# A change to a kernel

A Trainium2 kernel in raw Bass. Each change is traced through the code before it is run; then its result is given, and at the end why.

## The inputs

From the reference program:

~~~python
D_MODEL = 1024
BATCH = 1
SEQ = 256
DEPTH = 2
GRID_W = 64
CTX_LEN = 256
N_EVEN = (DEPTH + 1) // 2
N_ODD = DEPTH // 2
EPS = 1e-6
ROPE_HEAD_DIM = 64
ROPE_FREQS = ROPE_HEAD_DIM // 4
ROPE_BASE = 10000.0
SC_WIDTH = D_MODEL // 2
DA_HEADS = 4
DA_HEAD_DIM = ROPE_HEAD_DIM
DA_V_DIM = 2 * DA_HEAD_DIM
DA_QK_WIDTH = DA_HEADS * 2 * DA_HEAD_DIM
DA_WIDTH = DA_HEADS * DA_V_DIM
Q_BLOCK = 128
EVEN_SPLITS = (SC_WIDTH, 2 * SC_WIDTH, 3 * SC_WIDTH, 3 * SC_WIDTH + DA_QK_WIDTH, 3 * SC_WIDTH + 2 * DA_QK_WIDTH)
EVEN_IN = 3 * SC_WIDTH + 2 * DA_QK_WIDTH + DA_WIDTH
EVEN_OUT = SC_WIDTH + DA_WIDTH
POOL_WINDOWS = (2, 4, 8, 16)
POOL_RADII = tuple(w // 2 for w in POOL_WINDOWS)
POOL_GROUPS = 4
POOL_WIDTH = D_MODEL // 2
POOL_GROUP_DIM = POOL_WIDTH // POOL_GROUPS
RET_HEADS = 4
RET_QK_DIM = ROPE_HEAD_DIM
RET_V_DIM = 2 * RET_QK_DIM
RET_QK_WIDTH = RET_HEADS * RET_QK_DIM
RET_WIDTH = RET_HEADS * RET_V_DIM
RET_CHUNK = 128
ODD_OUT = POOL_WIDTH + RET_WIDTH
TOP_K = 4
def setup_inputs(seed=0):
    out = dict(first_inputs(seed))
    for name, value in second_inputs(seed + 1).items():
        if name != "x":
            out[name + "_2"] = value
    return out
def setup_inputs(seed=0):
    import zlib
    import numpy as np
    out = dict(_drawn_inputs(seed))
    spreads = {}
    factors = {'da_q_norm': 5.52,
     'da_k_norm': 4.811,
     'da_lq1': 7.666,
     'da_lk1': 8.0,
     'da_lq2': 6.449,
     'da_lk2': 8.0,
     'da_subln_g': 2.728,
     'pool_scale': 3.641,
     'ret_gn_g': 6.269,
     'ffn_conv_b': 8.0,
     'g_post_mix_2': 2.937,
     'attn_norm_w_2': 2.945,
     'hgrn_lb_2': 3.703,
     'hgrn_norm_w_2': 6.402,
     'g_post_ffn_2': 4.393,
     'b_router_2': 4.231,
     'b_gu_2': 8.0,
     'b_down_2': 8.0}
    for name, (base, spread) in spreads.items():
        noise = np.random.default_rng([zlib.crc32(name.encode()), seed]).standard_normal(out[name].shape)
        drawn = base * np.exp(spread * noise) if base else spread * noise
        out[name] = __import__('jax').numpy.asarray(drawn.astype(out[name].dtype))
    for name, factor in factors.items():
        out[name] = (out[name] * factor).astype(out[name].dtype)
    return out
~~~

## The kernel

This version passes the check below. Parts that the changes do not touch are left out, as marked.

~~~python
from contextlib import ExitStack
import numpy as np
import concourse.bass as bass
from concourse import mybir
ALU = mybir.AluOpType
ACT = mybir.ActivationFunctionType
AX = mybir.AxisListType
F32 = mybir.dt.float32
I32 = mybir.dt.int32
P = 128
D = 1024
DC = D // P
S = 256
T2 = 512
FFN = 2816
FC = FFN // P
EPS = 1e-6
LAM0 = 0.2
NE = 32
# ... lines 20 to 25 stand in the diff
HC = 32
VEC = [("cin", 16), ("c2", 8), ("mod_b0", 48), ("n1_0", 8), ("n2_0", 8), ("scw", 12), ("qg", 1), ("kg", 1),
       ("lq1", 1), ("lk1", 1), ("lq2", 1), ("lk2", 1), ("subln", 1), ("hlb", 8),
       ("mod_b1", 48), ("mod_b2", 48), ("n1_1", 8), ("n2_1", 8),
       ("pscale", 4), ("decf", 4), ("decb", 4), ("gng", 1),
       ("fcw_0", 66), ("fcw_1", 66), ("fcb_0", 22), ("fcb_1", 22),
       ("gpm", 8), ("gqm", 8), ("anw", 4), ("hnw", 4), ("gpf", 8), ("gqf", 8),
       ("bgu", 512), ("bdn", 256)]
TAB = [("ones", 256), ("eps", 1), ("ident", 128), ("bd64", 128), ("rot", 128), ("cos", 256), ("sin", 256),
       ("tri", 128), ("hmask", 128), ("rbase", 256), ("iota", 2 * CAP), ("bidx", MAXB + 1),
       ("hreset", 256), ("fold4", NE), ("fold", 64)]
LATE = [("lncnt", 512), ("invc", 1024)]
def offsets(spec):
    at, out = 0, {}
    for name, n in spec:
        out[name] = (at, n)
        at += n
    return out, at
VOFF, NV = offsets(VEC)
TOFF, NT = offsets(TAB)
VLATE, TLATE = VOFF["mod_b1"][0], TOFF["tri"][0]
def tables():
    t = {}
    p = np.arange(P)
    t["ident"] = np.eye(P)
    t["ones"] = np.ones((P, 2 * P))
# ... lines 52 to 74 left out
    t["iota"] = np.broadcast_to(np.arange(2 * CAP) % CAP, (P, 2 * CAP))
    t["bidx"] = np.broadcast_to(np.arange(MAXB + 1), (P, MAXB + 1))
# ... lines 77 to 80 left out
    return [np.ascontiguousarray(np.concatenate([np.asarray(t[n], np.float32).reshape(P, w) for n, w in spec], axis=1))
            for spec in (TAB, LATE)]
def program(nc, xin, vec, tab, late, brouter, mod_w, ev_w_in, ev_w_out, od_w_in, od_w_out, pool_w,
            ffn_w_up, ffn_w_down, w_ada, w_in2, w_out2, w_router, w_gu, w_down, out):
    with ExitStack() as ctx:
        def sb(name, shape, dt=F32):
# ... lines 87 to 96 stand in the diff
        modv = sb("modv", [P, 3, 48, 2])
        gsc = sb("gsc", [P, 6, DC, 2])
        cs = sb("cs", [P, DC, 32])
        sel = sb("sel", [P, 64])
        sm = sb("sm", [P, 128])
        brow = sb("brow", [1, NE])
        rows = sb("rows", [P, 2, 256])
        topi = sb("topi", [P, 8], mybir.dt.uint32)
        wr = sb("wr", [P, DC, NE])
        itab = rows.rearrange("p a b -> p (a b)")[:, 0:3 * (MAXB + 1)].bitcast(I32).rearrange("p (r b) -> p r b", r=3)
        bank = [ctx.enter_context(nc.psum_tensor(f"bank{i}", [P, 512], F32)) for i in range(8)]
        def V(name, a=0, b=None):
            at, n = VOFF[name]
            return vecs[:, at + a:at + (n if b is None else b)]
        def V1(name, i=0):
            return V(name, i, i + 1)
        def C(name, a=0, b=None):
            at, n = TOFF[name]
            return tabs[:, at + a:at + (n if b is None else b)]
        ident, ones, bd64, rotm = C("ident"), C("ones", 0, P), C("bd64"), C("rot")
        def late_row(i):
            return xT[:, i, S:T2]
# ... lines 119 to 131 left out
        w_full = [sem(f"w_full{i}") for i in range(RING)]
        w_used = sem("w_used")
        names = {}
        def G(name):
            if name not in names:
                names[name] = sem(name)
            return names[name]
# ... lines 139 to 142 left out
        places = []
        ring_now = [RING]
        ring_use = [[0, -1] for _ in range(RING)]
        def place():
            i = min(range(ring_now[0]), key=lambda i: ring_use[i][1])
            uses, last = ring_use[i]
            ring_use[i] = [uses + 1, len(places)]
            places.append((i, uses, last))
            return i, uses
        def full(eng, key):
            b, n = turn[key]
            eng.wait_ge(bank_full[b], n + 1)
            return bank[b]
# ... lines 156 to 158 left out
        def release(ins, key):
            ins.then_inc(bank_free[turn[key][0]], 1)
# ... lines 161 to 195 left out
        AM = [half(41), half(47)]
        ST = [[big[:, 21 + n // 4, P * (n % 4):P * (n % 4) + P] for n in range(8)],
# ... lines 198 to 200 left out
            q0 = 64 * (hs[0] % 2)
            return tiles[q0:q0 + 64, hs[0] // 2:hs[0] // 2 + len(hs), P * qt:P * qt + P]
        def a2_turned(c):
            return (0, 1, 2, 3) if c < 2 else (0, 1, 4, 5)
        def a2_stat(u):
# ... lines 206 to 215 stand in the diff
        GL = big[:, 6, :]
        LI = big[:, 7, :]
        SI = big[:, 8, :]
        AV = big[:, 9, :]
        AC = big[:, 10, :]
# ... lines 221 to 228 stand in the diff
        posn = big[:, 13, 0:64].rearrange("p (t e) -> p t e", t=2)
        gate = big[:, 13, 64:128].rearrange("p (t e) -> p t e", t=2)
        offt = big[:, 13, 128:128 + MAXB + 1]
        lg = big[:, 13, 192:256].rearrange("p (t e) -> p t e", t=2)
        lr = big[:, 13, 256:320].rearrange("p (t e) -> p t e", t=2)
        msk = big[:, 13, 320:384].rearrange("p (t e) -> p t e", t=2)
        cum = big[:, 13, 384:416]
# ... lines 236 to 244 stand in the diff
                for i in range(4)]
        WSUM = [wring[:, NARROW + 2 + i, :].rearrange("p (t k n) -> p t k n", t=4, k=4) for i in range(2)]
        PART = [[wring[:, NARROW + 4, 768 * i + S * x:768 * i + S * x + S] for x in range(3)] for i in range(2)]
        COUT = [tmp[:, 4:6, :], big[:, 22:24, :]]
        PRODUCTS = {}
        order = 0
        for i in range(NPAIR + 1):
            for name in (("first", "t4", "t2", "t1", "b21", "t3") if i == 0 else
                         ("first", "b22", "t2", "t1", "b21", "t3", "t4")):
# ... lines 254 to 257 left out
        def pair_banks(i, half):
            return [bank[4 * (i % 2) + x][:, 0:half] for x in range(4)]
        PAIR_SLOT = {}
        SUMMED = [(0, 5)] + [(1, part) for part in range(5)] + [(2, 1), (2, 2)]
        at_half = [wring[:, NARROW + i // 2, D * (i % 2):D * (i % 2) + D] for i in range(10)]
        MODW = at_half[0:3]
        LATEW, LATE_SUM = [wring[:, 9, 0:D], wring[:, 9, D:], wring[:, 10, 0:D]], [wring[:, 11, 0:D], wring[:, 11, D:]]
        ACC = [at_half[6:8], at_half[3:5], at_half[5:7], at_half[7:8], at_half[8:9], at_half[9:10],
# ... lines 266 to 272 left out
        MOE = {}
# ... lines 274 to 277 left out
        def _(pe):
            pending = [0]
            def mm(o, l, r, start, stop, inc=None):
                ins = pe.matmul(o, l, r, start=start, stop=stop, skip_group_check=True)
                if inc is not None:
                    ins.then_inc(inc, 1)
                elif pending[0]:
                    ins.then_inc(w_used, 1)
                    pending[0] -= 1
                return ins
            def claim(key, b=None):
                if b is None:
# ... lines 290 to 295 left out
                return bank[b], bank_full[b]
            def slot(src):
                stream.append(src)
                i, uses = place()
                pe.wait_ge(w_full[i], 16 * (uses + 1))
                return wring[:, i, :]
            def done():
                pending[0] += 1
            def stat(key, mat, srcs, waits):
                bk, fl = claim(key)
                for i, s in enumerate(srcs):
                    waits(i)
                    last = i == len(srcs) - 1
                    mm(bk[:, 0:s.shape[-1]], mat, s, i == 0, last, fl if last else None)
            def norm(n):
                T = NORM[n][2]
                stat(("stat", n), ones, [hT[:, c, 0:T] for c in range(DC)],
# ... lines 313 to 324 left out
            def modulation(m, part):
                w = (mod_w[0], mod_w[1], w_ada[0])[m].rearrange("(p t) n -> p t n", t=8)
                bk, fl = claim(("mr", m, part), 7)
                for s in range(4):
                    ws = slot((w[:, 2 * s:2 * s + 2, D * part:D * part + D], 2048)).rearrange("p (k n) -> p k n", k=2)
# ... lines 330 to 335 left out
            def reduce(m, part):
                i = SUMMED.index((m, part))
                ws = ACC[i]
# ... lines 339 to 354 left out
            def project(keys, src, n, T, wait=True, first=0, tok0=0):
                ws = slot(src).rearrange("p (k n) -> p k n", k=8)
# ... lines 357 to 364 left out
            def project_rows(tag, w, c0, n, tiles, cols=range(2)):
                for s in cols:
                    ws = slot(colsrc(w, c0 + 256 * s)).rearrange("p (k n) -> p k n", k=8)
# ... lines 368 to 374 left out
            def contract(tag, w, srcs, T, waits, behind=None, between=None):
                ng = (len(srcs) + 7) // 8
                for pair in range(4):
                    b2 = [claim((tag, 2 * pair + cc)) for cc in range(2)]
                    for g in range(ng):
                        k0, k1 = 8 * g, min(8 * g + 8, len(srcs))
                        ws = slot(colsrc(w, 256 * pair, 256, k0, k1)).rearrange("p (k n) -> p k n", n=256)
# ... lines 382 to 393 left out
            def ffn_seven(l, T):
                n, half = 1 + 2 * l, T // 2
                norm(n)
                own = {}
# ... lines 398 to 538 left out
            def fill(u, held):
                ws = held.rearrange("p (k n) -> p k n", k=8)
# ... lines 541 to 566 left out
            for h in range(4):
                stat(("os", h), ones, [hT[:, h, :]], lambda i: pe.wait_ge(G("o_squared"), h + 1))
# ... lines 569 to 617 left out
            ws = slot((pool_w[0].rearrange("g c d -> c g d"), 512))
# ... lines 619 to 658 left out
            def a_pv(pair):
# ... lines 660 to 663 left out
                for i in range(len(hs)):
                    for kt in range(qt + 1):
                        for u, (bk, fl) in zip(pair, bks):
                            h = A2[u][1][i]
                            q0 = 64 * (h % 2)
                            at = P * (i * (qt + 1) + kt)
# ... lines 670 to 678 left out
            def hgrn_in(h):
# ... lines 680 to 684 left out
                for g in range(4):
                    bk, fl = claim(("dl", h, g))
                    ns = [n for n in (g, g + 4) if n < 7]
                    for n in ns:
                        mm(bk[:, P * (n // 4):P * (n // 4) + P],
# ... lines 690 to 692 left out
            def hgrn_out(h):
# ... lines 694 to 696 left out
                for tt in range(2):
                    mm(bk[:, P * tt:P * tt + P], IR[tt][:, P * h:P * h + P], AM[h % 2][:, P * tt:P * tt + P],
                       tt == 0, False)
                for n in range(1, 8):
                    mm(bk[:, HC * n:HC * n + HC], ST[h % 2][n], QE[h][:, HC * n:HC * n + HC],
# ... lines 702 to 731 left out
            for h in range(4):
                stat(("or2", h), ones, [hT[:, 4 + h, 0:S]], lambda i: freed(pe, ("or", h)))
            contract("wo2", w_out2[0], CAT2, S, lambda k: pe.wait_ge(G("cat2"), k + 1))
            stat("post", ones, [hT[:, c, 0:S] for c in range(DC)], lambda c: freed(pe, ("wo2", c)))
# ... lines 736 to 738 left out
            for i in range(4):
                for q in range(4):
                    ins = mm(bk[NE * q:NE * q + NE, P * i:P * i + P], V("bgu")[:, 4 * q + i::16], ident, i == 0, i == 3)
            ins.then_inc(fl, 1)
            bk, fl = claim("bd")
            for i in range(2):
                for r in range(4):
                    ins = mm(bk[NE * r:NE * r + NE, P * i:P * i + P], V("bdn")[:, 2 * r + i::8], ident, i == 0, i == 1)
# ... lines 747 to 750 left out
            for k in range(DC):
                s = k % 4
                hwait(5, k)
                mm(bk[NE * s:NE * s + NE, 0:S], wr[:, k, :], hT[:, k, 0:S], k < 4, k >= 4, fl if k == DC - 1 else None)
            freed(pe, "lp")
            for tt in range(2):
                bk, fl = claim(("lg", tt))
                mm(bk[:, 0:NE], LP[:, P * tt:P * tt + P], C("fold4"), True, False)
                mm(bk[:, 0:NE], ones[0:1, :], brow[0:1, :], False, True, fl)
            def turn_h2(tt):
                for g in range(2):
                    bk, fl = claim(("h2", tt, g), 6 + g)
                    for i in range(4):
                        ins = pe.transpose(bk[:, P * i:P * i + P], hT[:, 4 * g + i, P * tt:P * tt + P], ident)
# ... lines 765 to 768 left out
            for tt in range(2):
                bk, fl = claim(("rank", tt))
                mm(bk[:, 0:NE], C("tri"), msk[:, tt, :], True, tt == 0, fl if tt == 0 else None)
                if tt:
                    mm(bk[:, 0:NE], ones, msk[:, 0, :], False, True, fl)
            bk, fl = claim("count")
            for tt in range(2):
                mm(bk[:, 0:NE], ones, msk[:, tt, :], tt == 0, tt == 1, fl if tt else None)
# ... lines 777 to 783 stand in the diff
                for r in range(4):
                    ins = mm(bk[NE * r:NE * r + NE, P * tt:P * tt + P], gate[:, tt, :], ident, tt == 0, tt == 1)
            ins.then_inc(fl, 1)
            base = len(stream)
# ... lines 788 to 796 stand in the diff
                if inc is not None:
                    ins.then_inc(inc, 1)
            def halves(bk, i):
                return bk[CAP * i:CAP * i + CAP, :]
            def kchunk(x, k):
                at = P * (k % 4) + CAP * (k // 4)
                return x[:, at:at + CAP]
            def gather(sels, inc):
                pe.wait_ge(G("m_sel"), sels)
# ... lines 806 to 812 stand in the diff
                    ins = pe.transpose(dst[:, P * c:P * c + P], src[:, P * c:P * c + P], ident)
                ins.then_inc(inc, 1)
            def turn_act(hf):
                for c in (2 * hf, 2 * hf + 1):
                    at = 256 * (c // 2) + c % 2
                    ins = pe.transpose(bank[6 + c // 2][:, P * c:P * c + P], AV[:, at:at + 255:2], ident)
                    if c % 2:
                        ins.then_inc(G("m_at"), 1)
            def token_ids(sels, inc):
                pe.wait_ge(G("m_sel"), sels)
                for tt in range(2):
                    xmm(bank[7][0:1, 0:CAP], IDS[:, tt:tt + 1], SEL[:, tt, :], tt == 0, tt == 1,
                        G("m_rows") if tt else inc)
            def bias():
# ... lines 827 to 835 stand in the diff
                            inc = G("m_glu") if q == 1 else G("m_lin")
                        elif t < 7 and q == 3:
                            inc = G("moe_used")
                        elif t == 0 and q == 0:
                            inc = first
                        xmm(halves(bank[4 + q // 2], q % 2), kchunk(XG, t), ws[:, T2 * q:T2 * q + T2], False, t == 7, inc)
            def down(e, n, ss=range(4)):
                for s in ss:
                    if s < 2:
                        pe.wait_ge(G("m_ac"), 2 * n + s - 1)
                    ws = wslot(GUC + s, e).rearrange("p (j n) -> p j n", j=2)
                    for j in range(2):
                        k = 2 * s + j
                        for i in range(2):
                            last = j == 1 and i == 1
                            xmm(halves(bank[6], i), kchunk(AC, k), ws[:, j, T2 * i:T2 * i + T2], k == 0, k == 7,
                                (G("m_y") if s == 3 else G("moe_used")) if last else None)
            def scatter(inc=None, halfway=None):
                for c4 in range(4):
                    if c4 == 2 and halfway:
                        halfway()
                    for i in range(2):
                        c = 4 * i + c4
                        xmm(bank[c // 2][:, S * (c % 2):S * (c % 2) + S],
                            YK[CAP * i:CAP * i + CAP, P * c4:P * c4 + P], SGT[CAP * i:CAP * i + CAP, :],
# ... lines 861 to 866 left out
            nblk = pe.value_load(itab[0:1, 2, MAXB:MAXB + 1], min_val=NE, max_val=MAXB - 1)
            pe.wait_ge(G("m_rows_out"), 1)
            flip(bank[7], XS, 4, G("m_x"))
# ... lines 870 to 872 left out
            gate_up(range(8), 0)
            gather(2, G("moe_used"))
# ... lines 875 to 877 left out
            for i in range(2):
                for r in range(4):
                    of = slice(NE * r, NE * r + NE)
                    xmm(accs[r][:, S * i:S * i + S], BD[of, P * i:P * i + P], GT[of, :], i == 0, True)
# ... lines 882 to 884 left out
            flip(bank[7], XS, 4, G("m_x"))
# ... lines 886 to 888 left out
            pe.wait_ge(G("m_oh"), 2)
            bias()
            down(0, 1, range(2))
            token_ids(3, None)
            down(0, 1, range(2, 4))
# ... lines 894 to 903 stand in the diff
                    pe.wait_ge(G("m_oh"), b + 2)
                    pe.wait_ge(G("m_lin_in"), b + 1)
                pe.wait_ge(G("m_yk"), b)
                scatter(None, banks_read)
                bias()
# ... lines 909 to 915 left out
            flip(bank[7], SGS.rearrange("p t s -> p (t s)"), 2, G("m_gt"))
# ... lines 917 to 920 left out
            for n, c in enumerate((0, 1, 2, 3, 6, 7, 4, 5)):
# ... lines 922 to 925 left out
                mm(bank[4][:, 0:S], ones, hT[:, c, 0:S], n == 0, n == DC - 1, G("fin_stat") if n == DC - 1 else None)
        @block.scalar
        def _(act):
            chain = [0]
            def link(ins):
                chain[0] += 1
                ins.then_inc(G("act_chain"), 1)
                act.wait_ge(G("act_chain"), chain[0])
            def A(o, i, f, **kw):
                return act.activation(o, i, f, **kw)
            def rstd(key, o, n, width):
                bk = full(act, key)
                r = A(o, bk[:, 0:width], ACT.Ln, scale=1.0 / n, bias=C("eps"))
# ... lines 939 to 943 left out
            def norm_root(n, ready):
# ... lines 945 to 947 left out
                for c in range(DC):
                    ready(c)
                    A(hT[:, c, 0:T], xT[:, c, 0:T], ACT.Square).then_inc(G("x_squared"), 1)
# ... lines 951 to 967 left out
            def ffn_seven(l, T):
                half = T // 2
                for i in range(NPAIR + 1):
                    if i < NPAIR:
                        act.wait_ge(G(f"st_prod{l}"), PRODUCTS[i, "first"])
                        if i >= 2:
                            act.wait_ge(G(f"st_c22{l}"), i - 1)
                        A(PART[i % 2][0][:, 0:half], pair_banks(i, half)[0], ACT.Copy).then_inc(G(f"st_p1{l}"), 1)
# ... lines 976 to 985 left out
                    if i < NPAIR:
# ... lines 987 to 992 left out
                        A(COUT[i % 2][:, 0, 0:half], pair_banks(i, half)[0], ACT.Copy).then_inc(G(f"st_c11{l}"), 1)
# ... lines 994 to 1090 left out
            act.dma_start(xT[:, 2:DC, S:T2], late.rearrange("p (k s) -> p k s", s=S)).then_inc(G("late_loaded"), 16)
            link(A(sm[:, 24:32], vecs[:, VOFF["decf"][0]:VOFF["decf"][0] + 8], ACT.Exp))
            link(A(sm[:, 24:32], sm[:, 24:32], ACT.Copy, scale=-1.0))
            def decay(h):
# ... lines 1095 to 1099 left out
                A(EXPB, DISTB, ACT.Exp, scale=sm[:, 28 + h:29 + h]).then_inc(G("decays"), 1)
# ... lines 1101 to 1133 left out
            A(sm[:, 32:36], sm[:, 32:36], ACT.Sigmoid).then_inc(G("lb"), 1)
# ... lines 1135 to 1164 left out
            def a_exp(u):
                qt, hs = A2[u]
                w = P * (qt + 1)
                st = a2_stat(u)
                act.wait_ge(G("a_max"), u + 1)
                for i in range(len(hs)):
                    ins = A(tmp[:, u % 4, w * i:w * i + w], tmp[:, u % 4, w * i:w * i + w], ACT.Exp,
                            bias=st[:, i:i + 1], accum_out=st[:, 4 + i:5 + i])
                ins.then_inc(G("a_exp"), 1)
            def a_copy(u):
# ... lines 1175 to 1177 left out
                release(A(tmp[:, 4 + u % 2, :], bk[:, :], ACT.Copy), ("apt", u))
            def a_take(u):
# ... lines 1180 to 1183 left out
                A(a2_heads(OA_ALL, u), o, ACT.Copy)
                release(A(a2_heads(hT[:, :, S:T2], u), o, ACT.Square), ("ao", u))
            def copy_kdt(h):
# ... lines 1187 to 1189 left out
                release(A(KDT[h % 2], bk[:, 0:S], ACT.Copy), ("kdt", h))
            def take_or(h):
                bk = full(act, ("or", h))
                A(OR[h], bk[:, 0:S], ACT.Copy)
# ... lines 1194 to 1229 left out
            for c in range(DC):
                bk = full(act, ("wo2", c))
                A(Y2[c], bk[:, 0:S], ACT.Copy, scale=pgain[:, c:c + 1])
# ... lines 1233 to 1236 left out
            release(A(BG, bk[:, :], ACT.Copy), "bg")
            bk = full(act, "bd")
            release(A(BD, bk[:, 0:S], ACT.Copy), "bd")
            norm(5, lambda c: act.wait_ge(G("x_mixed"), c + 1))
            bk = full(act, "lp")
            release(A(LP, bk[:, 0:S], ACT.Copy), "lp")
# ... lines 1243 to 1249 stand in the diff
                A(rt[:, 32 * tt:32 * tt + 32], lg[:, tt, :], ACT.Exp, bias=sm[:, 104 + tt:105 + tt]).then_inc(G("gate_exp"), 1)
            take_h2(1)
            bk = full(act, "gt")
            release(A(GT, bk[:, 0:S], ACT.Copy), "gt")
            def take_rows_x(n):
                act.wait_ge(G("m_rows"), n)
                A(XS, bank[7][:, :], ACT.Copy).then_inc(G("m_rows_out"), 1)
            def take_columns(n):
                act.wait_ge(G("m_xn"), n - 2)
                act.wait_ge(G("m_lin"), n - 1)
                A(XG, XN, ACT.Copy).then_inc(G("m_xg"), 1)
            def sig(n):
                act.wait_ge(G("m_glu_in"), n)
                A(SI, GL, ACT.Sigmoid, scale=1.702).then_inc(G("m_sig"), 1)
            def take_act(n):
# ... lines 1265 to 1270 stand in the diff
            act.wait_ge(G("tables"), 2)
            nblk = act.value_load(itab[0:1, 2, MAXB:MAXB + 1], min_val=NE, max_val=MAXB - 1)
# ... lines 1273 to 1284 stand in the diff
            for c in range(6):
                A(hT[:, c, 0:S], bank[c // 2][:, S * (c % 2):S * (c % 2) + S], ACT.Square).then_inc(G("fin_sq_act"), 1)
            act.wait_ge(G("fin_stat"), 1)
            link(A(tmp[:, 0, 0:S], bank[4][:, 0:S], ACT.Ln, scale=1.0 / D, bias=C("eps")))
            A(tmp[:, 0, 0:S], tmp[:, 0, 0:S], ACT.Exp, scale=-0.5).then_inc(G("fin_rstd"), 1)
        @block.vector
        def _(dve):
            chain = [0]
            v = dve
            def link(ins):
                chain[0] += 1
                ins.then_inc(G("dve_chain"), 1)
                dve.wait_ge(G("dve_chain"), chain[0])
            def TT(o, a, b, op):
                return v.tensor_tensor(o, a, b, op)
            def TS(o, a, s1, s2, op0, op1=None):
                return v.tensor_scalar(o, a, s1, s2, op0, op1) if op1 is not None else v.tensor_scalar(o, a, s1, None, op0)
# ... lines 1302 to 1319 left out
            def norm(n):
                T = NORM[n][2]
                dve.wait_ge(G("rstd"), n + 1)
                for c in range(DC):
                    TT(hT[:, c, 0:T], xT[:, c, 0:T], tmp[:, 0, 0:T], MUL).then_inc(G("x_scaled"), 1)
            def residual(tag, m, part, T):
                for c in range(DC):
                    bk = full(dve, (tag, c))
                    for hf in range(T // S):
                        ins = STT(xT[:, c, S * hf:S * hf + S], bk[:, S * hf:S * hf + S],
                                  modv[:, m, 8 * part + c, hf:hf + 1], xT[:, c, S * hf:S * hf + S], MUL, ADD)
# ... lines 1331 to 1333 left out
            def accumulate(m, part, ts=range(8)):
                i = SUMMED.index((m, part))
                for t in ts:
# ... lines 1337 to 1346 left out
            def residual_pair(tag, m, part, pair, T):
                for c in (2 * pair, 2 * pair + 1):
                    bk = full(dve, (tag, c))
                    for hf in range(T // S):
                        ins = STT(xT[:, c, S * hf:S * hf + S], bk[:, S * hf:S * hf + S],
                                  modv[:, m, 8 * part + c, hf:hf + 1], xT[:, c, S * hf:S * hf + S], MUL, ADD)
                    release(ins, (tag, c))
            def weight_sums(l, i):
                at, uses, last = places[PAIR_SLOT[l, i]]
                ws = wring[:, at, :].rearrange("p (k n) -> p k n", k=8)
                b11, b12, b21, b22 = ws[:, 0:4, 0:P], ws[:, 0:4, P:], ws[:, 4:8, 0:P], ws[:, 4:8, P:]
                t1, t2, t3, t4 = (WSUM[i % 2][:, t] for t in range(4))
                dve.wait_ge(w_full[at], 16 * (uses + 1))
# ... lines 1360 to 1457 left out
            TT(sm[0:64, 1:2], V("lq2")[0:64], V("lk2")[0:64], MUL).then_inc(G("lam_prod"), 1)
            TT(sm[:, 32:36], V("hlb", 0, 4), V("hlb", 4, 8), SUB).then_inc(G("lb_diff"), 1)
# ... lines 1460 to 1464 left out
            TS(sm[:, 4:5], sm[:, 2:3], sm[:, 3:4], LAM0, SUB, ADD).then_inc(G("lam"), 1)
# ... lines 1466 to 1483 left out
            def att_max(u):
# ... lines 1485 to 1491 left out
                TS(sm[:, o:o + 2], sm[:, o + 6:o + 8], -0.125, None, MUL).then_inc(G("att_max"), 1)
            def att_p(u):
# ... lines 1494 to 1496 left out
                e0, e1 = tmp[:, 2 * (u % 2), 0:w], tmp[:, 2 * (u % 2) + 1, 0:w]
# ... lines 1498 to 1501 left out
                STT(e0, e0, sm[:, o + 4:o + 5], e1, MUL, SUB).then_inc(G("att_p"), 1)
# ... lines 1503 to 1574 left out
                link(v.tensor_tensor_scan(cs_, C("ones"), RCAT[g], 0.0, MUL, ADD))
# ... lines 1576 to 1593 left out
            TS(sm[:, 36:40], sm[:, 32:36], -1.0, 1.0, MUL, ADD).then_inc(G("lb_rest"), 1)
            norm(4)
            dve.wait_ge(G("lb_rest"), 1)
            for h in range(4):
                freed(dve, ("frg", h))
                TS(KD[h], KE[h], sm[:, 36 + h:37 + h], sm[:, 32 + h:33 + h], MUL, ADD).then_inc(G("forget"), 1)
# ... lines 1600 to 1610 left out
            def gates(h):
# ... lines 1612 to 1616 left out
                TS(sm[:, 120:121], sm[:, 32:33], 1.0, None, MUL).then_inc(G("g_ready"), 1)
            def a_max(u):
                qt, hs = A2[u]
                n, w = len(hs), P * (qt + 1)
                st = a2_stat(u)
# ... lines 1622 to 1629 left out
                TS(st[:, 0:n], st[:, 4:4 + n], -1.0, None, MUL).then_inc(G("a_max"), 1)
            def a_p(u):
                qt, hs = A2[u]
                n, w = len(hs), P * (qt + 1)
                st = a2_stat(u)
# ... lines 1635 to 1637 left out
                TT(t, t, st[:, 0:n].unsqueeze(2).to_broadcast([P, n, w]), MUL).then_inc(G("a_p"), 1)
            def hgrn_states(h):
# ... lines 1640 to 1642 left out
                am, st = AM[h % 2], ST[h % 2]
# ... lines 1644 to 1646 left out
                for n in range(7):
                    bk = full(dve, ("dl", h, n % 4))
                    d = bk[:, P * (n // 4):P * (n // 4) + P]
                    if n == 0:
                        ins = v.tensor_copy(st[1], d)
                    else:
                        ins = STT(st[n + 1], st[n], DECAY(h)[:, n:n + 1], d, MUL, ADD)
# ... lines 1654 to 1658 left out
                TS(sm[:, 121:122], sm[:, 32:33], 1.0, None, MUL).then_inc(G("states"), 1)
# ... lines 1660 to 1691 left out
            for c in range(DC):
                link(TT(Y2[c], Y2[c], tmp[:, 0, 0:S], MUL))
                TT(xT[:, c, 0:S], xT[:, c, 0:S], Y2[c], ADD).then_inc(G("x_mixed"), 1)
            norm(5)
            top = sm[:, 40:56]
            idxf = sm[:, 56:64]
            for tt in range(2):
# ... lines 1699 to 1703 left out
                link(TS(sm[:, 104 + tt:105 + tt], top[:, 8 * tt:8 * tt + 1], -1.0, None, MUL))
                link(v.tensor_copy(idxf, topi[:, 0:8]))
                link(TS(msk[:, tt, :], C("iota", 0, NE), idxf[:, 0:1], None, ALU.is_equal))
                for i in range(1, 4):
                    ins = STT(msk[:, tt, :], C("iota", 0, NE), idxf[:, i:i + 1], msk[:, tt, :], ALU.is_equal, ADD)
# ... lines 1709 to 1712 left out
                TS(sm[:, 122:123], sm[:, 32:33], 1.0, None, MUL).then_inc(G("neg_top"), 1)
# ... lines 1714 to 1721 left out
            link(TS(nb, bk[:, 0:NE], float(CAP), 1.0, ALU.is_gt, ADD))
            for i in range(2, 4):
                ins = STT(nb, bk[:, 0:NE], float(CAP * i), nb, ALU.is_gt, ADD)
# ... lines 1725 to 1727 left out
            freed(dve, "count")
            link(v.tensor_tensor_scan(cum, C("ones", 0, NE), nb, 0.0, MUL, ADD))
            minus_p = C("rbase", 0, 1)
            link(TS(le, cum, minus_p, 0.0, ADD, ALU.is_le))
            link(TT(le2, le, cum, MUL))
            v.tensor_reduce(col[:, 0:1], le, AX.X, ADD)
# ... lines 1734 to 1741 stand in the diff
            TS(itab[:, 1, 0:NE], cum, -1.0, None, ADD)
            link(v.tensor_copy(itab[:, 2, MAXB:MAXB + 1], cum[:, NE - 1:NE]))
            TS(sm[:, 123:124], sm[:, 32:33], 1.0, None, MUL).then_inc(G("tables"), 1)
            for tt in range(2):
                dve.wait_ge(G("gate_exp"), tt + 1)
                link(v.tensor_tensor_reduce(out=gate[:, tt, :], in0=rt[:, 32 * tt:32 * tt + 32], in1=msk[:, tt, :],
                                            scale=1.0, scalar=0.0, op0=MUL, op1=ADD,
                                            accum_out=sm[:, 106 + tt:107 + tt]))
                link(v.reciprocal(sm[:, 108 + tt:109 + tt], sm[:, 106 + tt:107 + tt]))
                link(TS(gate[:, tt, :], gate[:, tt, :], sm[:, 108 + tt:109 + tt], None, MUL))
# ... lines 1752 to 1757 stand in the diff
            def select(e, b):
                for tt in range(2):
                    ins = TS(SEL[:, tt, :], C("iota", 0, CAP), offt[:, bass.ds(b, 1)], posn[:, tt, bass.ds(e, 1)], ADD,
                             ALU.is_equal)
                ins.then_inc(G("m_sel"), 1)
            def one_hot(e):
                one = C("fold").rearrange("p (l e) -> p l e", l=2)[:, :, bass.ds(e, 1)]
                v.tensor_copy(OH, one.to_broadcast([P, 2, CAP])).then_inc(G("m_oh"), 1)
            def gselect(e, b, n):
                for tt in range(2):
                    ins = TS(SGS[:, tt, :], C("iota"), offt[:, bass.ds(b, 1)], posn[:, tt, bass.ds(e, 1)], ADD,
                             ALU.is_equal)
                ins.then_inc(G("m_gs_raw"), 1)
                dve.wait_ge(G("m_gs_raw"), n)
                for tt in range(2):
                    ins = TS(SGS[:, tt, :], SGS[:, tt, :], gate[:, tt, bass.ds(e, 1)], None, MUL)
                ins.then_inc(G("m_gs"), 1)
            def take_x(n):
                dve.wait_ge(G("m_x"), n)
                v.tensor_copy(XG, bank[7][:, :]).then_inc(G("m_xg"), 1)
            def activate(n, e):
                dve.wait_ge(G("m_glu"), n)
                TS(GL, bank[4][:, :], 7.0, None, ALU.min).then_inc(G("m_glu_in"), 1)
                one_hot(e)
                dve.wait_ge(G("m_lin"), n)
                TS(LI, bank[5][:, :], 7.0, -7.0, ALU.min, ALU.max).then_inc(G("m_lin_in"), 1)
# ... lines 1784 to 1788 left out
                TT(AV, LI, SI, MUL).then_inc(G("m_act"), 1)
            def take_ids(n, held):
                dve.wait_ge(G("m_rows"), n + 1)
                if held is not None:
                    dve.wait_ge(G("m_xn"), held)
                v.tensor_copy(ITOK[0:1, :], bank[7][0:1, 0:CAP]).then_inc(G("m_tok"), 1)
            def take_y(n):
                dve.wait_ge(G("m_y"), n)
                v.tensor_copy(YK, bank[6][:, :]).then_inc(G("m_yk"), 1)
            dve.wait_ge(G("tables"), 2)
            nblk = dve.value_load(itab[0:1, 2, MAXB:MAXB + 1], min_val=NE, max_val=MAXB - 1)
            one_hot(0)
            select(0, 0)
            e1 = dve.value_load(itab[0:1, 0, 1:2], min_val=0, max_val=NE - 1)
            dve.wait_ge(G("m_rows"), 1)
            select(e1, 1)
            take_x(1)
            activate(1, e1)
            e2 = dve.value_load(itab[0:1, 0, 2:3], min_val=0, max_val=NE - 1)
# ... lines 1808 to 1811 left out
            with dve.Fori(1, nblk) as b:
                ep = dve.value_load(itab[0:1, 0, bass.ds(b - 1, 1)], min_val=0, max_val=NE - 1)
                en = dve.value_load(itab[0:1, 0, bass.ds(b + 1, 1)], min_val=0, max_val=NE - 1)
                es = dve.value_load(itab[0:1, 0, bass.ds(b + 2, 1)], min_val=0, max_val=NE - 1)
# ... lines 1816 to 1819 left out
                activate(b + 1, en)
                take_ids(b + 2, b)
            fgain = sm[:, 112:120]
            TT(fgain, V("gqf"), modv[:, 2, 40:48, 0], MUL)
            el = dve.value_load(itab[0:1, 0, bass.ds(nblk - 1, 1)], min_val=0, max_val=NE - 1)
# ... lines 1825 to 1832 stand in the diff
                ins = STT(YF[c], bank[c // 2][:, S * (c % 2):S * (c % 2) + S], fgain[:, c:c + 1], tmp[:, 0, 0:S], MUL, MUL)
                if c < DC - 1:
                    ins.then_inc(G("y_final"), 1)
                else:
                    link(ins)
                    TT(xT[:, c, 0:S], xT[:, c, 0:S], YF[c], ADD).then_inc(G("x_last"), 1)
        @block.gpsimd
        def _(pool):
            source = hT.rearrange("p (i c) t -> p i c t", i=2)
            target = XN.rearrange("p (c i s) -> p i c s", c=4, i=2)
            pool.wait_ge(G("tables"), 2)
            nblk = pool.value_load(itab[0:1, 2, MAXB:MAXB + 1], min_val=NE, max_val=MAXB - 1)
            with pool.Fori(1, nblk) as b:
                pool.wait_ge(G("m_tok"), b)
                pool.wait_ge(G("m_xg"), b + 1)
                pool.tensor_tensor(PACE, IDS[0:1, 0:1], IDS[0:1, 1:2], ALU.add)
                for g in range(CAP // 16):
                    _, toks = nc.values_load_multi_w_load_instructions(
                        ITOK[0:1, 16 * g:16 * g + 16], engines=[pool.engine], min_val=0, max_val=S - 1,
                        skip_runtime_bounds_check_because="each is 0 or the number of one token, below S")
                    for i, t in enumerate(toks):
                        s = 16 * g + i
                        ins = pool.tensor_copy(target[:, :, :, s:s + 1], source[:, :, :, bass.ds(t, 1)])
                ins.then_inc(G("m_xn"), 1)
            for c in range(DC - 1):
                pool.wait_ge(G("y_final"), c + 1)
                pool.tensor_tensor(xT[:, c, 0:S], xT[:, c, 0:S], YF[c], ALU.add).then_inc(G("x_final"), 1)
        @block.sync
        def _(sp):
            sp.dma_start(xT[:, :, :], xin).then_inc(G("x_loaded"), 16)
            n0 = MOE["slot0"]
            def load(n, src, w):
                i = places[n][0]
                sp.dma_start(wring[:, i, 0:w] if len(src.shape) == 2 else
                             wring[:, i, 0:w].rearrange("p (k n) -> p k n", k=src.shape[1]),
                             src).then_inc(w_full[i], 16)
            def wait_free(n):
                i, uses, last = places[n]
                if last >= 0:
                    sp.wait_ge(w_used, min(last + 1, n))
                if last == PAIR_SLOT["back", 0]:
                    for part in range(5):
                        full(sp, ("mr", 1, part))
                if last == PAIR_SLOT["back", 1]:
                    full(sp, ("mr", 2, 1))
                    full(sp, ("mr", 2, 2))
            def load_mod(n):
                m, part = SUMMED[n // 8]
                t = n % 8
                if n == 0:
                    sp.wait_ge(w_used, PAIR_SLOT["free"])
                if n == 8:
                    sp.wait_ge(G("st_prod0"), PRODUCTS[NPAIR - 1, "b22"])
                    sp.wait_ge(G("st_out0"), NPAIR)
                if n == 48:
                    sp.wait_ge(G("st_prod1"), PRODUCTS[NPAIR - 1, "b22"])
                    sp.wait_ge(G("st_out1"), NPAIR)
                if n >= 3:
                    sp.wait_ge(G("mod_acc"), summed[n - 2])
                w = (mod_w[0], mod_w[1], w_ada[0])[m].rearrange("(p t) n -> p t n", t=8)
                sp.dma_start(mod_tile(n), w[:, t, D * part:D * part + D]).then_inc(G(f"modw_in{n % 3}"), 16)
            at = PAIR_SLOT["down", 0] + NARROW - 1
            beside = {PAIR_SLOT["out"] + NARROW - 1: range(0, 8), at: range(8, 16), at + 1: range(16, 28),
                      at + 2: range(28, 38), at + 3: range(38, 48), PAIR_SLOT["down", 1] + NARROW - 1: range(48, 56),
                      PAIR_SLOT["down", 1] + NARROW: range(56, 64)}
            for n, (src, w) in enumerate(stream):
                wait_free(n)
                load(n, src, w)
                for k in beside.get(n, ()):
                    load_mod(k)
            def expert(s, e):
# ... lines 1904 to 1921 stand in the diff
            sp.wait_ge(G("stored"), 16 * DC)
def columns(a):
    return np.asarray(a).reshape(-1, P).T
def kernel(**inputs):
    import concourse.bacc as _bacc
# ... lines 1927 to 1964 left out
~~~

## The check

Each version is built for the chip and then run in the instruction-level simulator with its race detector on. The run must end, and the outputs must be finite and agree with the reference within bounds. A version can fail by a data race, a semaphore race, a deadlock, NaN or inf, wrong values, a read of memory that it has not written, or a refusal by the build. The simulator fills memory that was never written with NaN and refuses most reads of bytes that still belong to an earlier tile.

## Change 1, to the kernel above

~~~diff
--- before.py
+++ after.py
@@ -20,6 +20,7 @@
 CAP = 64
 MAXB = S * 4 // CAP + NE
 RING = 12
+AHEAD = 3
 NARROW = 7
 SLOT = 2048
 GUC = 8
@@ -87,10 +88,11 @@
             return ctx.enter_context(nc.sbuf_tensor(name, shape, dt))
         def sem(name):
             return ctx.enter_context(nc.semaphore(name))
-        wring = sb("wring", [P, RING, SLOT])
+        mem = sb("mem", [P, 24 * T2 + RING * SLOT])
+        big = mem[:, 0:24 * T2].rearrange("p (a b) -> p a b", b=T2)
+        wring = mem[:, 24 * T2:].rearrange("p (a b) -> p a b", b=SLOT)
         xT = sb("xT", [P, DC, T2])
         hT = sb("hT", [P, DC, T2])
-        big = sb("big", [P, 24, T2])
         tmp = sb("tmp", [P, 6, T2])
         vecs = sb("vecs", [P, NV])
         tabs = sb("tabs", [P, NT])
@@ -206,10 +208,11 @@
             return sm[:, 8 * (u % 4):8 * (u % 4) + 8]
         def DECAY(h):
             return sm[:, 64 + 8 * h:72 + 8 * h]
-        H2 = big[:, 0:4, :].rearrange("p a b -> p (a b)").rearrange("p (t d) -> p t d", t=2)
+        STAGE_AT = [T2 * 16, T2 * 20, 0]
+        STAGE = [mem[:, at:at + SLOT] for at in STAGE_AT]
         XS = big[:, 4, :]
         XG = big[:, 5, :]
-        XN = big[:, 20, :]
+        XN = XS
         IDS = big[:, 14, 2 * NE + 4:2 * NE + 6]
         PACE = big[0:1, 14, 2 * NE + 6:2 * NE + 7]
         ITOK = rows.rearrange("p a b -> p (a b)")[:, 512 - CAP:512].bitcast(I32)
@@ -221,8 +224,8 @@
         YK = big[:, 11, :]
         SGT = big[:, 12, 0:S]
         SEL = big[:, 12, S:S + 2 * CAP].rearrange("p (t s) -> p t s", t=2)
-        SGS = big[:, 23, 0:4 * CAP].rearrange("p (t s) -> p t s", t=2)
-        OH = big[:, 23, 4 * CAP:6 * CAP].rearrange("p (l s) -> p l s", l=2)
+        SGS = big[:, 15, 0:4 * CAP].rearrange("p (t s) -> p t s", t=2)
+        OH = big[:, 15, 4 * CAP:6 * CAP].rearrange("p (l s) -> p l s", l=2)
         BG = tmp[:, 1, :]
         BD = tmp[:, 2, 0:S]
         GT = tmp[:, 4, 0:S]
@@ -236,9 +239,12 @@
         rt = big[:, 13, 416:512]
         le = big[:, 14, 0:NE]
         le2 = big[:, 14, NE:2 * NE]
-        col = big[:, 14, 2 * NE:2 * NE + 3]
-        diag = big[:, 15, 0:2 * (MAXB + 1)]
+        col = big[:, 14, 2 * NE:2 * NE + 4]
+        ends = big[:, 14, 2 * NE + 8:3 * NE + 8]
+        diag = big[:, 14, 128:128 + 3 * (MAXB + 1)]
         LP = GL[:, 0:S]
+        def h2(tt, g):
+            return xT[:, 4 * tt + 2 * g:4 * tt + 2 * g + 2, S:T2]
         pgain = sm[:, 112:120]
         NPAIR = FC
         HSUM = [wring[:, NARROW + i // 2, 1024 * (i % 2):1024 * (i % 2) + 1024].rearrange("p (k s) -> p k s", k=4)
@@ -777,7 +783,7 @@
             turn_h2(1)
             pe.wait_ge(G("diag"), 1)
             bk, fl = claim("tab")
-            mm(bk[:, 0:2 * (MAXB + 1)], ones, diag, True, True, fl)
+            mm(bk[:, 0:3 * (MAXB + 1)], ones, diag, True, True, fl)
             pe.wait_ge(G("gates"), 1)
             bk, fl = claim("gt")
             for tt in range(2):
@@ -788,9 +794,14 @@
             MOE["slot0"] = base
             for s in range(RING):
                 place()
-            def wslot(s, e):
+            def wslot(s, e, b=None):
                 i, uses, last = places[base + s]
-                pe.wait_ge(w_full[i], e * 16 + 16 * (uses + 1))
+                if s >= AHEAD:
+                    pe.wait_ge(w_full[i], e * 16 + 16 * (uses + 1))
+                elif b is None:
+                    pe.wait_ge(w_full[i], 16 * (uses + 1))
+                else:
+                    pe.wait_ge(G("m_staged"), b * AHEAD + (s + 1 - AHEAD))
                 return wring[:, i, :]
             def xmm(o, l, r, start, stop, inc=None):
                 ins = pe.matmul(o, l, r, start=start, stop=stop, skip_group_check=True)
@@ -806,7 +817,7 @@
                 for tt in range(2):
                     for i in range(2):
                         last = tt == 1 and i == 1
-                        xmm(halves(bank[7], i), SEL[:, tt, :], H2[:, tt, T2 * i:T2 * i + T2], tt == 0, tt == 1,
+                        xmm(halves(bank[7], i).rearrange("p (a b) -> p a b", b=S), SEL[:, tt, :], h2(tt, i), tt == 0, tt == 1,
                             G("m_rows") if last else inc if (tt == 0 and i == 0) else None)
             def flip(dst, src, n, inc):
                 for c in range(n):
@@ -827,9 +838,9 @@
                 for hf, i in ((0, 0), (1, 1), (0, 1), (1, 0)):
                     rows_of = slice(64 * hf, 64 * hf + 64)
                     xmm(halves(bank[4 + hf], i), OH[rows_of, i, :], BG[rows_of, :], True, False)
-            def gate_up(ts, e, first=None):
+            def gate_up(ts, e, first=None, b=None):
                 for t in ts:
-                    ws = wslot(t, e)
+                    ws = wslot(t, e, b)
                     for q in range(4):
                         inc = None
                         if t == 7 and q % 2:
@@ -894,10 +905,10 @@
             with pe.Fori(1, nblk) as b:
                 e = pe.value_load(itab[0:1, 0, bass.ds(b, 1)], min_val=0, max_val=NE - 1)
                 pe.wait_ge(G("m_xg"), b + 1)
-                gate_up(range(2), e, G("moe_used"))
+                gate_up(range(2), e, G("moe_used"), b)
                 pe.wait_ge(G("m_gs"), b)
                 flip(bank[7], SGS.rearrange("p t s -> p (t s)"), 2, G("m_gt"))
-                gate_up(range(2, 8), e)
+                gate_up(range(2, 8), e, None, b)
                 pe.wait_ge(G("m_sgt"), b)
                 token_ids(b + 3, G("moe_used"))
                 def banks_read():
@@ -1243,7 +1254,7 @@
             def take_h2(tt):
                 for g in range(2):
                     bk = full(act, ("h2", tt, g))
-                    release(A(H2[:, tt, T2 * g:T2 * g + T2], bk[:, :], ACT.Copy), ("h2", tt, g))
+                    release(A(h2(tt, g), bk[:, :].rearrange("p (a b) -> p a b", b=S), ACT.Copy), ("h2", tt, g))
             take_h2(0)
             for tt in range(2):
                 act.wait_ge(G("neg_top"), tt + 1)
@@ -1265,6 +1276,16 @@
                 for hf in range(2):
                     act.wait_ge(G("m_at"), 2 * n + hf - 1)
                     A(AC[:, S * hf:S * hf + S], bank[6 + hf][:, S * hf:S * hf + S], ACT.Copy).then_inc(G("m_ac"), 1)
+            def stage(b, nxt, keep):
+                for s in range(AHEAD):
+                    act.wait_ge(G(f"m_stage{s}"), nxt * 16 + 16)
+                act.wait_ge(G("moe_used"), b * RING + AHEAD)
+                A(PACE, IDS[0:1, 0:1], ACT.Copy)
+                for s in range(AHEAD):
+                    i = places[MOE["slot0"] + s][0]
+                    own = 24 * T2 + SLOT * i
+                    A(wring[:, i, :], mem[:, bass.ds(keep * (own - STAGE_AT[s]) + STAGE_AT[s], SLOT)],
+                      ACT.Copy).then_inc(G("m_staged"), 1)
             def take_g(n):
                 act.wait_ge(G("m_gt"), n)
                 A(SGT, bank[7][:, 0:S], ACT.Copy).then_inc(G("m_sgt"), 1)
@@ -1273,12 +1294,18 @@
             take_rows_x(1)
             sig(1)
             take_rows_x(2)
+            e1 = act.value_load(itab[0:1, 0, 1:2], min_val=0, max_val=NE - 1)
+            keep0 = act.value_load(itab[0:1, 2, 0:1], min_val=0, max_val=1)
             take_act(1)
+            stage(0, e1, keep0)
             with act.Fori(1, nblk) as b:
+                nxt = act.value_load(itab[0:1, 0, bass.ds(b + 1, 1)], min_val=0, max_val=NE - 1)
+                keep = act.value_load(itab[0:1, 2, bass.ds(b, 1)], min_val=0, max_val=1)
                 take_g(b)
                 sig(b + 1)
                 take_columns(b + 2)
                 take_act(b + 1)
+                stage(b, nxt, keep)
             take_g(nblk)
             logs()
             act.wait_ge(G("moe_done"), 1)
@@ -1734,8 +1761,15 @@
             link(v.tensor_reduce(col[:, 1:2], le2, AX.X, ALU.max))
             TS(col[:, 0:1], col[:, 0:1], float(NE - 1), None, ALU.min)
             link(TS(col[:, 2:3], col[:, 1:2], minus_p, -float(CAP), ADD, MUL))
+            for st in range(AHEAD):
+                TS(big[:, 14, 300 + st:301 + st], sm[:, 32:33], 1.0, None, MUL).then_inc(G(f"m_stage{st}"), 16)
+            TS(ends, cum, minus_p, 1.0, ADD, ALU.is_equal).then_inc(G("ends"), 1)
+            dve.wait_ge(G("ends"), 1)
+            link(v.tensor_reduce(col[:, 3:4], ends, AX.X, ADD))
+            link(TS(col[:, 3:4], col[:, 3:4], -1.0, 1.0, MUL, ADD))
+            TS(diag[:, 2 * (MAXB + 1):], C("ident", 0, MAXB + 1), col[:, 3:4], None, MUL)
             TS(diag[:, 0:MAXB + 1], C("ident", 0, MAXB + 1), col[:, 0:1], None, MUL)
-            link(TS(diag[:, MAXB + 1:], C("ident", 0, MAXB + 1), col[:, 2:3], None, MUL))
+            link(TS(diag[:, MAXB + 1:2 * (MAXB + 1)], C("ident", 0, MAXB + 1), col[:, 2:3], None, MUL))
             TS(sm[:, 126:127], sm[:, 32:33], 1.0, None, MUL).then_inc(G("diag"), 1)
             for tt in range(2):
                 TS(IDS[:, tt:tt + 1], minus_p, -1.0, float(P * tt), MUL, ADD)
@@ -1752,6 +1786,7 @@
             TS(sm[:, 125:126], sm[:, 32:33], 1.0, None, MUL).then_inc(G("gates"), 1)
             bk = full(dve, "tab")
             v.tensor_copy(itab[:, 0, :], bk[:, 0:MAXB + 1])
+            v.tensor_copy(itab[:, 2, 0:MAXB], bk[:, 2 * (MAXB + 1):2 * (MAXB + 1) + MAXB])
             release(v.tensor_copy(offt, bk[:, MAXB + 1:2 * (MAXB + 1)]), "tab")
             freed(dve, "tab")
             TS(sm[:, 124:125], sm[:, 32:33], 1.0, None, MUL).then_inc(G("tables"), 1)
@@ -1825,8 +1860,8 @@
             gselect(el, nblk - 1, nblk)
             take_y(nblk)
             dve.wait_ge(G("moe_done"), 1)
-            link(v.tensor_copy(big[:, 19, :], bank[3][:, :]))
-            y = big[:, 19, :].rearrange("p (c s) -> p c s", s=S)
+            link(v.tensor_copy(SI, bank[3][:, :]))
+            y = SI.rearrange("p (c s) -> p c s", s=S)
             TT(hT[:, 6:8, 0:S], y, y, MUL).then_inc(G("fin_sq_dve"), 1)
             dve.wait_ge(G("fin_rstd"), 1)
             for c in range(DC):
@@ -1904,18 +1939,29 @@
                 if s < GUC:
                     return w_gu[0, e, P * s:P * s + P, :]
                 return w_down[0, e, 256 * (s - GUC):256 * (s - GUC) + 256, :].rearrange("(p j) n -> p j n", p=P)
+            def expert_at(s, e):
+                return (w_gu[0, bass.ds(e, 1), P * s:P * s + P, :].rearrange("a p n -> p (a n)") if s < GUC else
+                        w_down[0, bass.ds(e, 1), 256 * (s - GUC):256 * (s - GUC) + 256, :].rearrange(
+                            "a (p j) n -> p j (a n)", p=P))
             for s in range(RING):
                 wait_free(n0 + s)
                 load(n0 + s, expert(s, 0), SLOT)
+            sp.wait_ge(G("x_mixed"), DC)
+            for s in range(AHEAD):
+                sp.dma_start(STAGE[s], expert(s, 1)).then_inc(G(f"m_stage{s}"), 16)
             sp.wait_ge(G("tables"), 1)
-            with sp.Fori(1, NE) as e:
+            with sp.Fori(1, NE - 1) as e:
                 c = sp.value_load(itab[0:1, 1, bass.ds(e - 1, 1)], min_val=0, max_val=MAXB - 2)
-                for s in range(RING):
+                for s in range(AHEAD, RING):
                     sp.wait_ge(G("moe_used"), c * RING + (s + 1))
-                    src = (w_gu[0, bass.ds(e, 1), P * s:P * s + P, :].rearrange("a p n -> p (a n)") if s < GUC else
-                           w_down[0, bass.ds(e, 1), 256 * (s - GUC):256 * (s - GUC) + 256, :].rearrange(
-                               "a (p j) n -> p j (a n)", p=P))
-                    load(n0 + s, src, SLOT)
+                    load(n0 + s, expert_at(s, e), SLOT)
+                for s in range(AHEAD):
+                    sp.wait_ge(G("m_staged"), c * AHEAD + (s + 1))
+                    sp.dma_start(STAGE[s], expert_at(s, e + 1)).then_inc(G(f"m_stage{s}"), 16)
+            c = sp.value_load(itab[0:1, 1, NE - 2:NE - 1], min_val=0, max_val=MAXB - 2)
+            for s in range(AHEAD, RING):
+                sp.wait_ge(G("moe_used"), c * RING + (s + 1))
+                load(n0 + s, expert(s, NE - 1), SLOT)
             for c in range(DC):
                 sp.wait_ge(G("x_final") if c < DC - 1 else G("x_last"), c + 1 if c < DC - 1 else 1)
                 sp.dma_start(out[P * c:P * c + P, :], xT[:, c, 0:S]).then_inc(G("stored"), 16)
~~~

### Trace

1. Hunks in order.
 - `AHEAD = 3`.
 - `big` and `wring` become views of one `mem`.
 - `H2` gives way to `h2(tt, g)` in `xT[:, :, S:T2]`; `STAGE` covers `big` rows 16-19, 20-23 and 0-3; `XN = XS`.
 - `SGS` and `OH` move to row 15; `col` gets a fourth column; `ends` and a wider `diag` go into row 14.
 - PE: the "tab" matmul has 147 columns; `wslot` waits on `m_staged` for s < 3 inside the loop; `gather` and `gate_up` follow.
 - ACT: `take_h2` writes the new place; new `stage` copies into ring slots; `nxt` and `keep` are loaded.
 - DVE: 16s are added to `m_stage0..2`; `ends`, `keep` and `itab` row 2 are filled; the last copy uses `SI`.
 - SP: experts go ahead into `STAGE`; slots 0-2 are no longer loaded in the loop.

2. Space. `mem` is 24*512 + 12*2048 = 36864 words, exactly what the two tensors held, so nothing grows. The STAGE offsets 8192, 10240 and 0, each 2048 long, end inside `big` at 12288.

3. Row 14 by words: `le`, `le2` 0-63, `col` 64-67, `IDS` 68-69, `PACE` 70, `ends` 72-103, `diag` 128-274, dummies 300-302. MAXB is 1024/64 + 32 = 48, so 3*49 = 147 and `diag` ends at 275. No overlap.

4. Does `keep` mean what `stage` needs? On partition p, `cum + minus_p == 1` marks cum = p+1, so p is the last block of an expert (`minus_p` serves as -p in the printed `IDS` line). `nb` is at least 1, so cum is strictly rising and the sum is 0 or 1; `keep` = 1 minus that. The diagonal product with `ones` places it in columns 98-146, and `itab[:, 2, 0:MAXB]` takes 48 of them, leaving index 48, the `nblk` word, intact. ACT waits `tables` 2 before loading it. This holds.

5. Are gathered rows intact? `take_h2` turns 512 bank columns into `[P, 2, 256]` over chunks 4tt+2g and the next, and `gather` reads the same chunks with an output view of the same shape. Its writes precede the PE reads by the unchanged path around `take_h2`. The old content of chunks 2 to 7 there is the late tables, whose readers are in left-out layer code. The printed final additions and stores use 0:S only.

6. XN on XS. ACT writes XS twice and PE's flips read it. Pool iteration 1 waits `m_xg` 2; the second increment follows a `take_x` that waited on the second flip (its call is in left-out lines). Pool iteration b+1 waits `m_xg` b+2, which `take_columns(b+2)` posts on completing its read of XN. Closed.

7. Slot counts. For block b the `first` increment brings `moe_used` to 12b, then t = 0, 1, 2 bring 12b+3. `stage(b)` waits `b * RING + AHEAD` = 12b+3, so PE is through with slots 0-2. PE in trip b waits 3b-2, 3b-1, 3b for s = 0, 1, 2; `stage(b-1)` posts exactly those. Trip 1 needs 1, 2, 3, given by `stage(0, e1, keep0)`.

8. Last trips. `stage(nblk-1)` loads `nxt` = 31 through the clamp and waits 31*16+16 = 512. Posted: 16 by DVE, 16 for expert 1, then 30 loop loads (experts 2 to 31), 480; the total is 512. The DMA of expert e+1 into STAGE waits `c * AHEAD + (s + 1)`, the copy of expert e by `stage(c)`. SP's slot 11 wait, 12c+12, needs block c+1's first matmul, which needs `stage(c)`, whose data SP issued a trip earlier. No cycle.

9. Can the `m_stage` wait be met by different increments? DVE adds 16 and the first STAGE DMA adds 16, with no order between them. For e1 = 1 the wait is 32 and needs both. For e1 = 0 it is 16, which either can meet; then `keep` is 1 and the stage bytes are not used. Whether expert 0 has two blocks depends on the data. A possible semaphore race, not a certain one.

10. STAGE's first load waits `x_mixed` 8. Earlier users of rows 0-3 and 16-23, such as `AM` and `ST`, feed work that ends in Y2, ahead of that count; other placements are in left-out lines. From there the printed new names stay off those rows: `SGS` and `OH` are in row 15, XN in row 4.

11. `stage` also has `A(PACE, IDS[0:1, 0:1], ACT.Copy)`. Who else writes PACE? Pool: `pool.tensor_tensor(PACE, IDS[0:1, 0:1], IDS[0:1, 1:2], ALU.add)` in every trip, on the same word 70 of partition 0. Is there an order?
 - ACT trip b: `take_columns(b+2)` waits `m_xn` b, so Pool's write of trip b is before `stage(b)`.
 - Pool trip b+1 waits `m_tok` b+1 and `m_xg` b+2. The latter is posted by `take_columns(b+2)`, earlier in ACT's trip than `take_act(b+1)` and `stage(b)`.
 - `m_tok` b+1 comes from DVE's `take_ids(b+2, b)`, which needs `token_ids(b+3)` on PE in trip b. That follows `gate_up` of block b, which depends on `stage(b-1)`, not `stage(b)`.
 - In the other direction, ACT before `stage(b)` waits `m_at`, `m_stage` and `moe_used` 12b+3, none posted by Pool's trip b+1.
 So neither write of PACE precedes the other.

12. The first trip by numbers: ACT's `stage(0)` follows `take_act(1)`; Pool trip 1 waits `m_tok` 1 and `m_xg` 2, which DVE posts. Does `m_xg` 2 follow `stage(0)`? The printed `take_x` waits only `m_x`, a PE flip of XS filled by `take_rows_x(2)`, which stands before `stage(0)` in ACT's stream. The pair is unordered there also. The Trainium skill's architecture page says engines run in parallel and synchronize only through semaphores, and no semaphore links these two writes. The value is never read, so results would not show it, but a race detector looks at the bytes.

13. Weighing. The staging counts, shapes and spaces hold, and a deadlock is not in sight. The two unordered writes of PACE by ACT and Pool occur on every schedule and every trip; the `m_stage` mix depends on the routing. The forecast is a data race on PACE, with some doubt whether the detector reports a word that no one reads.

Verdict before the run: it fails with a data race (chance of passing: 22 in 100).

### Result

The version failed with a data race.

~~~text
RaceCondition: Single-core race (core 0)
WRITE(mem) without proper synchronization with prior op WRITE(mem) which is Activation instruction #647, but this WRITE is only synchronized with Activation instructions through #646.
Prior Instruction I-6155 : ACT Activation wait:S[moe_used]>=3 out=[dt.float32@mem_set+7238:[[36864, 1], [1, 1]]] in=[dt.float32@mem_set+7236:[[36864, 1], [1, 1]], 0, 1, 0] func=ActivationFunctionType.Copy 
Current Instruction I-9072 :  PL TensorTensor wait:S[m_xg]>=R[Pool_tmp_9069] out=[dt.float32@mem_set+7238:[[36864, 1], [1, 1]]] in=[dt.float32@mem_set+7236:[[36864, 1], [1, 1]], dt.float32@mem_set+7237:[[36864, 1], [1, 1]]] op=AluOpType.add 
~~~

## Trying a fix

Steps 11 and 12 found this: ACT #647 with `moe_used` >= 3 is the `A(PACE, ...)` of `stage(0)`, and Pool's I-9072 writes the same word, mem offset 7238. ACT needs a pacing word of its own; word 71 of row 14 is unclaimed in print.

~~~diff
--- before.py
+++ after.py
@@ -216,4 +216,5 @@
         IDS = big[:, 14, 2 * NE + 4:2 * NE + 6]
         PACE = big[0:1, 14, 2 * NE + 6:2 * NE + 7]
+        PACE_ACT = big[0:1, 14, 2 * NE + 7:2 * NE + 8]
         ITOK = rows.rearrange("p a b -> p (a b)")[:, 512 - CAP:512].bitcast(I32)
         GL = big[:, 6, :]
@@ -1281,5 +1282,5 @@
                     act.wait_ge(G(f"m_stage{s}"), nxt * 16 + 16)
                 act.wait_ge(G("moe_used"), b * RING + AHEAD)
-                A(PACE, IDS[0:1, 0:1], ACT.Copy)
+                A(PACE_ACT, IDS[0:1, 0:1], ACT.Copy)
                 for s in range(AHEAD):
                     i = places[MOE["slot0"] + s][0]
~~~

ACT then writes word 71 and Pool word 70; `ends` starts at 72, and both engines only read `IDS`. Successive ACT writes are separated by the `m_staged` and `moe_used` exchange with PE. No count or space total changes. The remaining risks are an owner of word 71 in left-out lines and a later fault in the loop or the tail. The `m_stage` wait of step 9 was passed before this message, so a pass is likelier than not. Chance of passing: 80 in 100.

The patched version passed the check.

The run confirms that a word of ACT's own removes the race: the patch cures it, adds no wait and gives up no overlap or part of the change. It also shows no conflict on the new word with these inputs. It does not prove each hunk alone, and the patched version was not run on a chip.

## Why change 1 failed

The deciding rule stands in the failing run's message: a write must be ordered after an earlier write to the same bytes, whether or not anyone reads them. Before the change Pool was the only printed writer of PACE, so no order with ACT was needed. No printed line reads the word, so by the code either order leaves every result unchanged; on a chip, not run.

The trace in hindsight. The forecast was right. Steps 11 and 12 decided it: they name both writers, find no semaphore between them, and reach the first trip.

Step 9 is loose in "16, which either can meet". DVE adds its 16 before it posts `tables`, and ACT waits `tables` 2 before `stage(0)`, so for `e1` = 0 the wait is already met by DVE's add. So the possible race does not stand, although the increment of the first STAGE DMA, which that wait does not count, is ordered neither after the wait nor after DVE's add. No value suffers, since `keep` is 1 there. The patched version keeps these lines and passed.

Step 7's `first` increment holds for b of 1 and up. Block 0's call `gate_up(range(8), 0)` passes none and its count starts at 0, so 12b+3 holds there too.

Step 13's "every trip" holds for Pool's trips but not for ACT's. `stage(nblk-1)` follows Pool's last trip, nblk-1, through `take_columns`, and no later Pool write exists. The unordered copies are `stage(0)` to `stage(nblk-2)`.

Steps 5, 6 and 10 lean on left-out lines; the patched version keeps those placements.

To carry over. When a copied pacing or dummy instruction is added on another engine, check who else writes its scratch word: two engines writing one word need their writes ordered, by one semaphore or through a chain over other engines, even if nobody reads it. Where no order is wanted, give each engine its own word.
